# A change to a kernel

A Trainium2 kernel in raw Bass. Each change is traced through the code before it is run; then its result is given, and at the end why.

## The inputs

From the reference program:

~~~python
D_MODEL = 2048
BATCH = 1
SEQ = 256
DEPTH = 1
BLOCK = 128
N_BRANCH = 4
BRANCH_W = D_MODEL // 4
A_HEADS = 4
A_HD = BRANCH_W // (2 * A_HEADS)
B_WIDTH = BRANCH_W
B_BLOCKS = 8
B_CONV = 4
B_C = 8.0
C_HEADS = 4
C_HD = BRANCH_W // C_HEADS
D_HEADS = 8
D_KV = 2
D_GROUP = D_HEADS // D_KV
D_HD = BRANCH_W // D_HEADS
WINDOW = 128
D_FF = -(-8 * D_MODEL // (3 * 256)) * 256
IN_SIZES = (
    2 * A_HEADS * A_HD, 2 * A_HEADS * A_HD, 2 * A_HEADS * A_HD,
    B_WIDTH, B_WIDTH,
    C_HEADS * C_HD, C_HEADS * C_HD, C_HEADS * C_HD, C_HEADS,
    D_HEADS * D_HD, D_KV * D_HD, D_KV * D_HD,
    N_BRANCH * D_MODEL,
)
IN_COLS = sum(IN_SIZES)
RMS_EPS = 1e-6
NEG_INF = -1e30
BLK = 128
EPS = 1e-6
NEG = -1e30
TINY = 1e-30
FORCE = 1e4
A_DILATIONS = (1, 4, 16)
A_WINDOWS = (128, 512, 2048)
A_GROUPS = 3
A_HD_2 = 128
B_HEADS = 16
B_KV = 2
B_REP = B_HEADS // B_KV
B_HD = 64
CMP_LEN = 32
CMP_STRIDE = 16
CMP_HIDDEN = 128
SLC_LEN = 64
N_SEL = 16
WIN = 512
N_BRANCH_2 = 2
def setup_inputs(seed=0):
    out = dict(first_inputs(seed))
    for name, value in second_inputs(seed + 1).items():
        if name != "x":
            out[name + "_2"] = value
    return out
def setup_inputs(seed=0):
    import zlib
    import numpy as np
    out = dict(_drawn_inputs(seed))
    spreads = {}
    factors = {'b_gate': 5.916,
     'diff_lk1': 2.735,
     'diff_lq2': 2.823,
     'diff_subln': 3.683,
     'lru_ba': 8.0,
     'lru_bx': 8.0,
     'swa_sinks': 8.0,
     'norm_ffn': 2.813,
     'norm_mix_2': 6.435,
     'pe_cmp_k_2': 8.0,
     'norm_x_2': 8.0,
     'norm_mem_2': 8.0,
     'norm_ffn_2': 34.68,
     'norm_final_2': 32.313}
    for name, (base, spread) in spreads.items():
        noise = np.random.default_rng([zlib.crc32(name.encode()), seed]).standard_normal(out[name].shape)
        drawn = base * np.exp(spread * noise) if base else spread * noise
        out[name] = jnp.asarray(drawn.astype(out[name].dtype))
    for name, factor in factors.items():
        out[name] = (out[name] * factor).astype(out[name].dtype)
    return out
~~~

## The kernel

This version passes the check below. Parts that the changes do not touch are left out, as marked.

~~~python
from contextlib import ExitStack, contextmanager
from collections import defaultdict
import math
import numpy as np
import concourse.bass as bass
from concourse import mybir
F32 = mybir.dt.float32
BF16 = mybir.dt.bfloat16
F32R = mybir.dt.float32r
I32 = mybir.dt.int32
U32 = mybir.dt.uint32
ALU = mybir.AluOpType
ACT = mybir.ActivationFunctionType
AX = mybir.AxisListType
P = 128
D = 2048
T = 256
KC = D // P
DFF = 5632
FT = DFF // P
NEG = -1e30
EPS = 1e-6
LAM_INIT = 0.8 - 0.6 * math.exp(-0.0)
RING = 4
HW = D // 2
BRANCHES = 4
N_KEYS = 128
TOPK = 16
HALF = N_KEYS // 2
C_CMP = 15
PARAMS = {}
# ... lines 32 to 41 left out
N_PARAMS = _at
SLOPE_A, SLOPE_D, SLOPE_DIL, SLOPE_B = 0, 4, 12, 24
A_Q, A_K, A_V, B_X, B_G, C_Q, C_K, C_V, D_Q, D_K, D_V, GATES = 0, 4, 8, 12, 16, 20, 24, 28, 32, 36, 37, 38
Q2, K2, V2, BQ2, BKV2, GATES2 = 0, 12, 24, 36, 44, 50
def weight_stream():
    full = D
    s = []
    def rows(name, tensor, at, n):
        s.append((name + "_a", 1, [(tensor, at + k, 0, full) for k in range(2)]))
        if n > 4:
            s.append((name, n // 4 - 1, [(tensor, at + 2 + k, 4, full) for k in range(4)]))
        s.append((name + "_z", 1, [(tensor, at + n - 2 + k, 0, full) for k in range(2)]))
# ... lines 54 to 72 left out
    for half in range(2):
        e = half * HALF
        s.append((f"u{half}", HALF // 8, [("expert_u_2", e + k, 8, full) for k in range(8)]))
        rows(f"v{half}", "expert_v_2", e, HALF)
    return s
class Counts:
    def __init__(self, engine, sems, found):
        self.engine, self.sems, self.found = engine, sems, found
        self.n = defaultdict(int)
        self.turn, self.per, self.last = None, {}, None
        self.held = {}
    def at(self, key, more=0):
        v = self.n[key] + more
        per = self.per.get(key, 0)
        return v if self.turn is None or not per else self.turn * per + v
    def up(self, key):
        self.n[key] += 1
        self.last = key
        return self.sems[key], 1
    def next(self, key, unit=1):
        self.n["got " + key] += 1
        v = self.at("got " + key)
        return self.sems[key], v * unit
    def own(self):
        return self.sems[self.last], self.at(self.last)
    @contextmanager
    def loop(self, name, eng, turns):
        if self.engine == "PE":
            self.last = None
        if self.last is not None:
            eng.wait_ge(*self.own())
        if turns == 1:
            yield 0
            return
        start = dict(self.n)
        self.per, self.held, self.last = LOOP_COUNTS.get(self.engine + " " + name, {}), {}, None
        with eng.Fori(0, turns) as i:
            self.turn = i
            yield i
            if self.last is not None and self.engine != "PE":
                eng.wait_ge(*self.own())
        added = {k: v - start.get(k, 0) for k, v in self.n.items() if v != start.get(k, 0)}
        if added != self.per:
            self.found[self.engine + " " + name] = added
        for k, v in added.items():
            self.n[k] = start.get(k, 0) + turns * v
        self.turn, self.per, self.held = None, {}, {}
def hold(eng, sem, value):
    if not isinstance(value, int) or value > 0:
        eng.wait_ge(sem, value)
LOOP_COUNTS = {
    "PE mix": {"full_a0": 4, "begun": 40, "full_a1": 4, "full_a2": 4, "full_a3": 4, "full_v4": 4, "full_v6": 4, "full_v7": 4, "full_v5": 4},
    "PE out": {"begun": 8, "got xkl_ready": 4},
    "PE ffn": {"full_a0": 1, "begun": 8, "full_a1": 1, "full_v4": 1, "full_v5": 1},
    "PE down": {"begun": 8, "got xkl_ready": 4},
    "PE mix2": {"full_a0": 4, "begun": 24, "full_a1": 4, "full_v4": 4, "full_v5": 4},
    "PE out2": {"begun": 8, "got xkl_ready": 4},
    "PE mem_kv": {"full_h0": 2, "begun": 4, "full_h1": 2, "full_a2": 2},
    "PE pq": {"full_a0": 2, "begun": 8, "full_a1": 2, "full_v2": 2},
    "PE route0": {"full_v2": 2, "full_v3": 2, "full_v4": 2, "full_v5": 2, "got oh_ready": 16, "got lr_ready": 16},
    "PE u0": {"full_a0": 4, "begun": 16, "full_a1": 4},
    "PE v0": {"begun": 8, "got xkl_ready": 4},
    "PE route1": {"full_a2": 2, "full_a3": 2, "full_a4": 2, "full_a5": 2, "got oh_ready": 16, "got lr_ready": 16},
    "PE u1": {"full_a0": 4, "begun": 16, "full_a1": 4},
    "PE v1": {"begun": 8, "got xkl_ready": 4},
    "ACT mix": {"hi": 40, "got land0": 5, "got land1": 5, "got land2": 5, "got land3": 5, "free_a1": 4, "free_a2": 4, "free_a3": 4, "free_a0": 4, "gate_ready": 4},
    "ACT out": {"hi": 8, "got land0": 1, "got land1": 1, "got land2": 1, "got land3": 1, "xkh_ready": 4},
    "ACT ffn": {"hi": 8, "got land0": 1, "got land1": 1, "got land2": 1, "got land3": 1, "free_a1": 1, "free_a0": 1, "gate_ready": 2},
    "ACT down": {"hi": 8, "got land0": 1, "got land1": 1, "got land2": 1, "got land3": 1, "xkh_ready": 4},
    "ACT mix2": {"hi": 24, "got land0": 3, "got land1": 3, "got land2": 3, "got land3": 3, "free_a1": 4, "free_a0": 4, "gate_ready": 4},
    "ACT out2": {"hi": 8, "got land0": 1, "got land1": 1, "got land2": 1, "got land3": 1, "xkh_ready": 4},
    "ACT mem_kv": {"hi": 4, "got land0": 1, "got land1": 1, "got land2": 1, "got land3": 1, "free_a2": 2, "got full_h0": 2, "half": 4, "got full_h1": 2},
    "ACT pq": {"hi": 8, "got land0": 1, "got land1": 1, "got land2": 1, "got land3": 1, "free_a1": 2, "free_a0": 2},
    "ACT route0": {"free_a2": 1, "free_a3": 1},
    "ACT u0": {"hi": 16, "got land0": 2, "got land1": 2, "got land2": 2, "got land3": 2, "free_a1": 4, "free_a0": 4},
    "ACT v0": {"hi": 8, "got land0": 1, "got land1": 1, "got land2": 1, "got land3": 1, "xkh_ready": 4},
    "ACT route1": {"free_a2": 2, "free_a3": 2, "free_a4": 2, "free_a5": 2},
    "ACT u1": {"hi": 16, "got land0": 2, "got land1": 2, "got land2": 2, "got land3": 2, "free_a1": 4, "free_a0": 4, "gate_ready": 8, "got gate_free": 8},
    "ACT v1": {"hi": 8, "got land0": 1, "got land1": 1, "got land2": 1, "got land3": 1, "xkh_ready": 4},
    "DVE mix": {"dve": 12, "lo": 40, "got land0": 5, "got land1": 5, "got land2": 5, "got land3": 5, "free_v6": 4, "free_v7": 4, "got gate_ready": 4, "free_v4": 4, "free_v5": 4},
    "DVE out": {"lo": 8, "got land0": 1, "got land1": 1, "got land2": 1, "got land3": 1, "xkl_ready": 4, "got xkh_ready": 4},
    "DVE ffn": {"lo": 8, "got land0": 1, "got land1": 1, "got land2": 1, "got land3": 1, "got gate_ready": 2, "free_v4": 1, "free_v5": 1},
    "DVE down": {"lo": 8, "got land0": 1, "got land1": 1, "got land2": 1, "got land3": 1, "xkl_ready": 4, "got xkh_ready": 4},
    "DVE mix2": {"dve": 4, "lo": 24, "got land0": 3, "got land1": 3, "got land2": 3, "got land3": 3, "got gate_ready": 4, "free_v4": 4, "free_v5": 4},
    "DVE out2": {"lo": 8, "got land0": 1, "got land1": 1, "got land2": 1, "got land3": 1, "xkl_ready": 4, "got xkh_ready": 4},
    "DVE mem_kv": {"lo": 4, "got land0": 1, "got land1": 1, "got land2": 1, "got land3": 1, "got half": 4, "free_h0": 2, "free_h1": 2},
    "DVE pq": {"lo": 8, "got land0": 1, "got land1": 1, "got land2": 1, "got land3": 1, "free_v2": 2},
    "DVE route0": {"free_v2": 2, "free_v3": 2, "free_v4": 2, "free_v5": 2, "er_ready": 8, "oh_ready": 16},
    "DVE u0": {"dve": 58, "lo": 16, "got land0": 2, "got land1": 2, "got land2": 2, "got land3": 2},
    "DVE v0": {"lo": 8, "got land0": 1, "got land1": 1, "got land2": 1, "got land3": 1, "xkl_ready": 4, "got xkh_ready": 4},
    "DVE route1": {"er_ready": 8, "oh_ready": 16},
    "DVE u1": {"lo": 16, "got land0": 2, "got land1": 2, "got land2": 2, "got land3": 2, "got gate_ready": 8, "gate_free": 8},
    "DVE v1": {"lo": 8, "got land0": 1, "got land1": 1, "got land2": 1, "got land3": 1, "xkl_ready": 4, "got xkh_ready": 4},
    "Pool route0": {"got er_ready": 8, "lr_ready": 16},
    "Pool route1": {"got er_ready": 8, "lr_ready": 16},
}
def build(nc, dram, out):
    found = {}
    stream = weight_stream()
    names = [s[0] for s in stream]
    ctx = ExitStack()
    with ctx:
        S = {}
        def sem(*keys):
            for key in keys:
                S[key] = ctx.enter_context(nc.semaphore(key))
        sem("params_in", "x_in0", "x_in1", "x_in2", "x_in3", "mem_in", "gates_in", "small_in", "keys_in", "mem_normed", "wk_in", "wv_in", "out_done", "table_ready")
        sem(*[f"land{s}" for s in range(RING)])
        sem("hi", "lo", "begun")
        for b in range(8):
            sem(*[f"{what}_{e}{b}" for what in ("full", "free") for e in "av"])
        sem("act", "dve", "pool")
        sem("xh_ready", "xl_ready", "sq_ready", "tmp_ready", "h_ready", "src_ready", "rs_var", "rs_std")
        sem("scored", "exped", "normed", "gate_ready", "gate_free", "conv_ready", "small_hi", "small_lo")
        sem("lru_exp", "lru_m", "lru_s", "lsm_a", "lsm_b", "lsm_c", "cum_ready")
        sem("a_ms", "a_sd", "a_y", "cmp_in", "cmp_hid", "cmp_s", "kv_ready")
        sem("top_m", "top_e", "idx_ready", "lr_ready", "er_ready", "oh_ready", "g_stored", "w1_free", "lam_a", "lam_b", "masks_free", "out_ready", "y_ready", "xkh_ready", "xkl_ready", "kv2_ready")
        sem("spread", "a_ready")
        def sb(name, shape, dt=F32):
            return ctx.enter_context(nc.sbuf_tensor(name, shape, dt))
        ps = ctx.enter_context(nc.psum_tensor("ps", [P, 8, 512], F32))
        hT = sb("hT", [P, KC, T])
        x2 = sb("x2", [P, KC, 2, T], F32R)
        xh, xl = x2[:, :, 0, :], x2[:, :, 1, :]
        raw = sb("raw", [P, RING, D])
        wh = sb("wh", [P, 4, HW], F32R)
        wl = sb("wl", [P, 4, HW], F32R)
        par = sb("par", [P, N_PARAMS])
        ident = sb("ident", [P, P])
        ones = sb("ones", [P, P])
        nd_causal = sb("nd_causal", [P, 2, T])
        nd_cmp = sb("nd_cmp", [P, 2, C_CMP])
        ok_cmp = sb("ok_cmp", [P, 2, C_CMP])
        iota = sb("iota", [P, P])
        iota_hi = sb("iota_hi", [P, P])
        xkh = sb("xkh", [P, 2, T], F32R)
        xkl = sb("xkl", [P, 2, T], F32R)
        rstd = sb("rstd", [P, T])
        small = sb("small", [P, 64])
        nmax = sb("nmax", [P, 8])
        ssum = sb("ssum", [P, 8])
        rinv = sb("rinv", [P, 8])
        arena0 = (nc.sbuf_base + 63) // 64 * 64
        arena_bytes = (nc.sbuf_usable_end - arena0) // 64 * 64 - 64
        def at(name, kb, shape, dt=F32):
            size = int(np.prod(shape[1:])) * (2 if dt == BF16 else 4)
            assert kb * 1024 + size <= arena_bytes, (name, kb, size, arena_bytes)
            return nc.alloc_sbuf_tensor_at(name, shape, dt, offset=arena0 + int(kb * 1024))
        y2 = at("y2", 0, [P, 16, 2, T], F32R)
        yh, yl = y2[:, :, 0, :], y2[:, :, 1, :]
        tmp = at("tmp", 32, [P, KC, T])
        xc = at("xc", 32, [P, 4, T])
        gg = at("gg", 36, [P, 4, T])
        rr = at("rr", 40, [P, 4, T])
        ii = at("ii", 44, [P, 4, T])
        wab = at("wab", 48, [P, 2, 4, P])
        aa = at("aa", 52, [P, 4, T])
        tt = at("tt", 56, [P, 4, T])
        xpad = at("xpad", 69, [P, T + 4])
        pr = at("pr", 32, [P, 4, 2, T])
        pt = at("pt", 40, [P, 4, 512])
        qs = at("qs", 48, [P, 3, T])
        ks = at("ks", 51, [P, 3, T])
        vs = at("vs", 54, [P, 6, 2, P])
        nd2 = at("nd2", 60, [P, 3, 2, T])
        triu = at("triu", 66, [P, 2, T])
        gln = at("gln", 68, [P, P])
        mscr = at("mscr", 71, [P, P])
        ysb = at("ysb", 69, [P, 2, P])
        vt = at("vt", 80, [P, T])
        cumq = at("cumq", 70.25, [P, 32])
        small_w = at("small_w", 71, [P, KC * 48])
        dist_i = at("dist_i", 66, [P, 2, T], I32)
        dist_m = at("dist_m", 68, [P, 2, T], I32)
        mask_f = at("mask_f", 76, [P, 2, T])
        w1 = at("w1", 32, [P, 32, P])
        small_h = at("small_h", 76, [P, KC * 48], F32R)
        small_l = at("small_l", 79, [P, KC * 48], F32R)
        w1v = [at(f"w1v{q}", (12, 28, 50, 56)[q], [P, 8, P]) for q in range(4)]
        narrow = at("narrow", 69, [P, T])
        xw = at("xw", 48, [P, 32, C_CMP])
        kcv = at("kcv", 64, [P, 2, T])
        kd = at("kd", 60, [P, 2, 2, T])
        kcd = at("kcd", 66, [P, 2, 16])
        vcd = at("vcd", 66.5, [P, 2, 64])
        w2 = at("w2", 74, [P, 2, P])
        hid_c = at("hid_c", 66.25, [P, 2, 16])
        sc = at("sc", 67, [P, 2, 2, 16])
        pc = at("pc", 56, [P, 2, 2, P])
        ptc = at("ptc", 58, [P, 2, T])
        bg2 = at("bg2", 75, [P, 2, 48])
        mixT = at("mixT", 32, [P, KC, T])
        gt = at("gt", 48, [P, 8, T])
        mtmp = at("mtmp", 56, [P, T])
        hidT = at("hidT", 0, [P, FT, T])
        gt2 = at("gt2", 48, [P, 2, T])
        memT = at("memT", 0, [P, KC, T])
        kx = at("kx", 56, [P, 4, T])
        vx = at("vx", 60, [P, 4, 2, P])
        yx = at("yx", 64, [P, 4, T])
        ag = at("ag", 0, [P, HALF, T])
        e1t = rstd
        e2t = at("e2t", 64, [P, T])
        gate_parts = at("gate_parts", 65, [P, 3, T], BF16)
        rest = at("rest", 66.5, [P, T])
        oh_l = at("oh_l", 68, [P, 2, 8, P], BF16)
        oh_r = at("oh_r", 72, [P, 2, 8, HALF], BF16)
        oh_g = at("oh_g", 74, [P, 2, 3, 8, HALF], BF16)
        gt3 = at("gt3", 79, [P, 2, T])
        keysT = at("keysT", 82, [P, 2, P])
        qt = at("qt", 80, [P, 2, T])
        svs = at("svs", 48, [P, 8, 4 * P])
        sv = at("sv", 78, [P, 4, P])
        sv2 = at("sv2", 64, [P, 4, P])
        vtop = at("vtop", 66, [P, 4, TOPK])
        itop = at("itop", 66.25, [P, 4, TOPK], U32)
        itf = at("itf", 66.5, [P, 4, TOPK])
        ctop = at("ctop", 66.75, [P, 2, TOPK])
        cidx = at("cidx", 67, [P, 2, TOPK], U32)
        cij = at("cij", 67.25, [P, 2, 2, TOPK], U32)
        cijf = at("cijf", 67.75, [P, 2, 2, TOPK])
        cand = at("cand", 69, [P, 2, 256])
        cand2 = at("cand2", 71, [P, 2, 256])
        eqb = at("eqb", 73, [P, 2, 256])
        etab = at("etab", 75, [P, 3, 2, P])
        def p_col(name, j=0, n=1):
            o, w = PARAMS[name]
            return par[:, o + j:o + j + n]
        def p_dyn(name, j):
            o, w = PARAMS[name]
            return par[:, bass.ds(j + o, 1)]
        def one(ap3):
            return ap3.rearrange("p o t -> p (o t)")
        def dyn(t, j):
            return t[:, j, :] if isinstance(j, int) else one(t[:, bass.ds(j, 1), :])
        route_base = []
        marks = {}
        def routed(eng, half, i, b):
            bank = (b + 2) % 4
            eng.wait_ge(S[f"full_{'va'[half]}{2 + bank}"], i * 2 + (route_base[half][bank] + (b + 2) // 4))
        block = ctx.enter_context(nc.Block())
        @block.sync
        def _(sp):
            k = Counts("SP", S, found)
            sp.dma_start(par[:], dram["params"]).then_inc(S["params_in"], 16)
            for q in range(4):
                c = slice(4 * q, 4 * q + 4)
                sp.dma_start(hT[:, c, :], dram["x"][:, c, :]).then_inc(S[f"x_in{q}"], 16)
            sp.dma_start(wab[:], dram["w_ab"]).then_inc(S["gates_in"], 16)
            sp.dma_start(keysT[:], dram["sub_keys"]).then_inc(S["keys_in"], 16)
            sent = 0
            def send(chunk, turn, ordinal, slot):
                tensor, first, step, width = chunk
                if not isinstance(ordinal, int) or ordinal >= RING:
                    sp.wait_ge(S["hi"], 2 * ordinal - 2 * RING + 2)
                    sp.wait_ge(S["lo"], 2 * ordinal - 2 * RING + 2)
                src = dram[tensor]
                idx = first + (step * turn if step else 0)
                src = src[idx] if isinstance(idx, int) else src[bass.ds(idx, 1)].rearrange("o p w -> (o p) w")
                sp.dma_start(raw[:, slot, 0:width], src).then_inc(S[f"land{slot}"], 16)
            for name, turns, chunks in stream:
                n = len(chunks)
                if turns == 1:
                    for j in range(n):
                        send(chunks[j], 0, sent + j, (sent + j) % RING)
                else:
                    assert n % RING == 0 and sent >= RING
                    with sp.Fori(0, turns) as i:
                        for j in range(n):
                            send(chunks[j], i, i * n + (sent + j), (sent + j) % RING)
                sent += turns * n
            sp.wait_ge(S["out_ready"], 1)
            sp.dma_start(out, tmp[:]).then_inc(S["out_done"], 16)
            sp.wait_ge(S["out_done"], 16)
        @block.tensor
        def _(pe):
            k = Counts("PE", S, found)
            mm = nc.tensor.matmul
            fresh = []
            def reserve(*banks):
                for b in banks:
                    for e in "av":
                        key = f"full_{e}{b}"
                        if k.held.get(key, 0) != k.n[key]:
                            hold(pe, S[f"free_{e}{b}"], k.at(key))
                            k.held[key] = k.n[key]
            def unit():
                pe.wait_ge(S["hi"], k.at("begun", 1))
                pe.wait_ge(S["lo"], k.at("begun", 1))
                return k.n["begun"] % 4
            def high():
                pe.wait_ge(S["hi"], k.at("begun", 1))
                return k.n["begun"] % 4
            def low():
                pe.wait_ge(S["lo"], k.at("begun"))
            def begin(ins, first):
                if first:
                    ins.then_inc(*k.up("begun"))
            def quarter(kc):
                if fresh and kc % 4 == 0:
                    pe.wait_ge(*fresh[kc // 4])
            def tile_T(b, reader="a"):
                reserve(b)
                o = ps[:, b, 0:T]
                for kc0 in range(0, KC, 8):
                    j = high()
                    for kc in range(kc0, kc0 + 8):
                        quarter(kc)
                        c = slice(kc % 8 * P, (kc % 8 + 1) * P)
                        begin(mm(o, wh[:, j, c], xh[:, kc, :], start=kc == 0, stop=False), kc % 8 == 0)
                        mm(o, wh[:, j, c], xl[:, kc, :], start=False, stop=False)
# ... lines 384 to 389 left out
            def turn_V(taken, b):
                reserve(taken, b)
                for i in range(2):
                    m = nc.tensor.transpose(ps[:, b, i * P:(i + 1) * P], vt[:, i * P:(i + 1) * P], ident[:])
                m.then_inc(*k.up(f"full_a{b}"))
# ... lines 395 to 427 left out
            def residual(name, n):
                reserve(*range(8))
                rows(True, False)
                rows(False, False)
                if n > 4:
                    with k.loop(name, pe, n // 4 - 1):
                        for _ in range(4):
                            rows(False, False)
                rows(False, False)
                rows(False, True)
            def sum_squares():
                reserve(0)
                for q in range(4):
                    pe.wait_ge(*k.next("sq_ready"))
                    for kc in range(4 * q, 4 * q + 4):
                        m = mm(ps[:, 0, 0:T], ones[:], tmp[:, kc, :], start=kc == 0, stop=kc == KC - 1)
                m.then_inc(*k.up("full_v0"))
            def normed_x():
                fresh.extend([k.next("xl_ready") for q in range(4)])
# ... lines 447 to 460 left out
            def staged(*banks):
                reserve(*banks)
            def qk(b, q, key, lo=0, hi=P, more=None):
                reserve(b)
                for i in range(2):
                    o = ps[:, b, i * T:(i + 1) * T]
                    m = mm(o, q[lo:hi, i * P:(i + 1) * P], key[lo:hi, :], start=True, stop=more is None)
                    if more is not None:
                        m = more(o)
                m.then_inc(*k.up(f"full_v{b}"))
            BLOCKS = ((0, 0), (1, 0), (1, 1), (0, 1))
            def turn_probs(maps, n_blocks=3):
                for m in maps:
                    reserve(2 + m)
                    for n, (i, kt) in enumerate(BLOCKS[:n_blocks]):
                        ins = nc.tensor.transpose(ps[:, 2 + m, n * P:(n + 1) * P],
                                                  pr[:, m, i, kt * P:(kt + 1) * P], ident[:])
                    ins.then_inc(*k.up(f"full_a{2 + m}"))
            def pv_T(o, v, m, first, last):
                mm(o, v(0), pt[:, m, 0:T], start=first, stop=False, skip_group_check=True)
                return mm(o[:, P:T], v(1), pt[:, m, T:T + P], start=False, stop=last, skip_group_check=True)
# ... lines 482 to 528 left out
            def fox_finish(hh):
                pe.wait_ge(*k.next("normed"))
                turn_probs([0])
                staged(2)
                reserve(6)
                pv_T(ps[:, 6, 0:T], lambda kt: vs[:, hh, kt, :], 0, True, True).then_inc(*k.up("full_v6"))
# ... lines 535 to 543 left out
                def less_cum(o):
                    for st in range(2):
                        m = mm(o, cumq[:, 16 + st:17 + st].to_broadcast([P, P]), triu[:, st, :],
                               start=False, stop=st == 1)
                    return m
# ... lines 549 to 593 left out
            def dil_finish(hh):
                pe.wait_ge(*k.next("normed"))
                turn_probs([0, 1, 2])
                staged(2, 3, 4)
                reserve(6)
                for g in range(3):
                    m = pv_T(ps[:, 6, 0:T], lambda kt: vs[:, 3 * hh + g, kt, :], g, g == 0, g == 2)
                m.then_inc(*k.up("full_v6"))
# ... lines 602 to 712 left out
            def route(b):
                reserve(b)
                for s in range(8):
                    o = ps[:, b, s * HALF:(s + 1) * HALF]
                    for part in range(3):
                        m = mm(o, oh_l[:, b % 2, s, :], oh_g[:, b % 2, part, s, :], start=part == 0, stop=part == 2)
                return m
# ... lines 720 to 722 left out
            with k.loop("pq", pe, 4):
                for h in range(2):
# ... lines 725 to 728 left out
                    for i in range(2):
                        for side in range(2):
                            c = (2 * i + side) * P
                            m = mm(ps[:, 2, c:c + P], qt[:, side, i * P:(i + 1) * P], keysT[:, side, :],
                                   start=True, stop=True)
                    m.then_inc(*k.up("full_v2"))
# ... lines 735 to 744 left out
            with k.loop("route0", pe, 4):
                for b in range(8):
# ... lines 747 to 749 left out
                    route(2 + b % 4).then_inc(*k.up(f"full_v{2 + b % 4}"))
            residual("v0", HALF)
            route_base.append([k.at(f"full_a{2 + b}") for b in range(4)])
            with k.loop("route1", pe, 4):
# ... lines 754 to 758 left out
            with k.loop("u1", pe, 8):
                for b in range(8):
                    tile_T(b % 2)
            residual("v1", HALF)
            sum_squares()
        @block.scalar
        def _(act):
            k = Counts("ACT", S, found)
            f = nc.scalar.activation
            def own():
                act.wait_ge(*k.own())
            def take(b):
                act.wait_ge(S[f"full_a{b}"], k.at(f"free_a{b}", 1))
            def flag(key):
                own()
                f(small[:, 60:61], ones[:, 0:1], ACT.Copy).then_inc(*k.up(key))
            def half(free=False, width=HW):
# ... lines 776 to 781 left out
                c = u % 2 * HW
                f(wh[:, u % 4, 0:width], raw[:, ring, c:c + width], ACT.Copy).then_inc(*k.up("hi"))
            def split(free=False, width=HW):
                half()
                half(free, width)
            def done(b):
                half()
                take(b)
                half(True)
            def done_v(b, count):
                half()
                act.wait_ge(S[f"full_v{b}"], count)
                half(True)
            def xsplit(src, n, begun):
                x = k.n["xkh_ready"] % 2
                hold(act, S["begun"], begun)
                f(xkh[:, x, :], dyn(src, n), ACT.Copy).then_inc(*k.up("xkh_ready"))
            def residual(src, name, n, more=True):
                act.wait_ge(*k.next("src_ready"))
                for j in range(2):
                    xsplit(src, j, k.at("hi", -4))
                if n > 4:
                    with k.loop(name, act, n // 4 - 1) as i:
                        for j in range(4):
                            split()
                            xsplit(src, i * 4 + (2 + j), k.at("hi", -3))
                for j in range(2):
                    split()
                    xsplit(src, n - 2 + j, k.at("hi", -3))
                if more:
                    split()
# ... lines 813 to 827 left out
            def evac(b, dst, scale=None):
                take(b)
                src = ps[:, b, 0:T]
                if scale is None:
                    f(dst, src, ACT.Copy).then_inc(*k.up(f"free_a{b}"))
                else:
                    f(dst, src, ACT.Copy, scale=scale).then_inc(*k.up(f"free_a{b}"))
            def flat(t):
                return t.rearrange("p a b -> p (a b)")
            def exps(maps, joint=False):
                for m in maps:
                    for i in range(2):
                        bias = nmax[:, i:i + 1] if joint else nmax[:, 2 * m + i:2 * m + i + 1]
                        ins = f(pr[:, m, i, :], pr[:, m, i, :], ACT.Exp, bias=bias,
                                accum_out=ssum[:, 2 * m + i:2 * m + i + 1])
                        last = m == maps[-1] and i == 1
                        ins.then_inc(*k.up("exped" if last else "act"))
            def probs_out(maps, n_blocks=3):
                for m in maps:
                    take(2 + m)
                    w = n_blocks * P
                    f(pt[:, m, 0:w], ps[:, 2 + m, 0:w], ACT.Copy).then_inc(*k.up(f"free_a{2 + m}"))
# ... lines 850 to 877 left out
            def diff_out():
                probs_out([0])
                act.wait_ge(*k.next("a_ms"))
                f(small[:, 54:56], small[:, 54:56], ACT.Sqrt).then_inc(*k.up("a_sd"))
# ... lines 882 to 976 left out
            def spread(b, dst):
                for g in range(2):
                    for h in range(2):
                        last = f(dst[64 * h:64 * h + 64, g, :], ps[64 * g:64 * g + 64, b, 0:T], ACT.Copy)
                        last.then_inc(*k.up(f"free_a{b}" if g + h == 2 else "act"))
# ... lines 982 to 1009 left out
            def nsa_out():
                probs_out([0, 1, 2, 3])
                take(7)
                f(flat(ptc[0:C_CMP, :, :]), ps[0:C_CMP, 7, :], ACT.Copy).then_inc(*k.up("free_a7"))
# ... lines 1014 to 1054 left out
            with k.loop("pq", act, 4):
                for h in range(2):
                    for side in range(2):
                        done(side)
                        evac(side, qt[:, side])
            with k.loop("u0", act, 8) as i:
                for j in range(8):
# ... lines 1062 to 1065 left out
            f(etab[:, 2], etab[:, 2], ACT.Exp).then_inc(*k.up("top_e"))
            residual(ag, "v0", HALF)
            for q in range(4):
                act.wait_ge(*k.next("h_ready"))
# ... lines 1070 to 1077 left out
            with k.loop("u1", act, 8):
                for j in range(8):
# ... lines 1080 to 1083 left out
                    flag("gate_ready")
            residual(ag, "v1", HALF, more=False)
            norm(hT, parts=False)
        @block.vector
        def _(dve):
            k = Counts("DVE", S, found)
            v = nc.vector
            def own():
                dve.wait_ge(*k.own())
            def take(b):
                dve.wait_ge(S[f"full_v{b}"], k.at(f"free_v{b}", 1))
            def flag(key):
                own()
                v.memset(small[:, 63:64], 0.0).then_inc(*k.up(key))
            def step(ins):
                ins.then_inc(*k.up("dve"))
                own()
            def half(width=HW):
# ... lines 1102 to 1106 left out
                c = u % 2 * HW
                v.tensor_tensor(wl[:, u % 4, 0:width], raw[:, ring, c:c + width], wh[:, u % 4, 0:width].bitcast(F32),
                                ALU.subtract).then_inc(*k.up("lo"))
            def split(width=HW):
                half()
                half(width)
            def xsplit(src, n):
                x = k.n["xkl_ready"] % 2
                dve.wait_ge(*k.next("xkh_ready"))
                v.tensor_tensor(xkl[:, x, :], dyn(src, n), xkh[:, x, :].bitcast(F32),
                                ALU.subtract).then_inc(*k.up("xkl_ready"))
            def residual(src, name, n, more=True):
                flag("src_ready")
                for j in range(2):
                    xsplit(src, j)
                if n > 4:
                    with k.loop(name, dve, n // 4 - 1) as i:
                        for j in range(4):
                            split()
                            xsplit(src, i * 4 + (2 + j))
                for j in range(2):
                    split()
                    xsplit(src, n - 2 + j)
                if more:
                    split()
                for b in range(8):
                    take(b)
                    h = hT[:, 2 * b:2 * b + 2, :]
                    v.tensor_tensor(h, h, ps[:, b, :].rearrange("p (a t) -> p a t", a=2),
                                    ALU.add).then_inc(*k.up(f"free_v{b}"))
                    if b % 2:
                        flag("h_ready")
            def norm(src, gain, dst=None):
# ... lines 1140 to 1145 left out
                def lower(q):
                    c = slice(4 * q, 4 * q + 4)
                    dve.wait_ge(*k.next("xh_ready"))
                    v.tensor_tensor(xl[:, c, :], tmp[:, c, :], xh[:, c, :].bitcast(F32),
                                    ALU.subtract).then_inc(*k.up("xl_ready"))
                for q in range(4):
                    for kc in range(4 * q, 4 * q + 4):
# ... lines 1153 to 1163 left out
            def slope(i):
                return p_col("slopes", i) if isinstance(i, int) else p_dyn("slopes", i)
            def score(m, mask, slope_col):
                take(2 + m)
                v.scalar_tensor_tensor(pr[:, m], mask, slope_col, ps[:, 2 + m, :].rearrange("p (i s) -> p i s", i=2),
                                       ALU.mult, ALU.add).then_inc(*k.up(f"free_v{2 + m}"))
            def bring_max(n, key="scored"):
                own()
                v.tensor_reduce(nmax[:, 0:2 * n], pr[:, 0:n].rearrange("p m i s -> p (m i) s"), AX.X, ALU.max,
                                negate=True).then_inc(*k.up(key))
            def normalise(n, key="normed"):
                rows = pr[:, 0:n].rearrange("p m i s -> p (m i) s")
                v.tensor_tensor(rows, rows, rinv[:, 0:2 * n].unsqueeze(2).to_broadcast([P, 2 * n, T]),
                                ALU.mult).then_inc(*k.up(key))
            def take_y(b, n, lo=0):
                take(b)
                src = ps[:, b, 0:T]
                step(v.tensor_copy(dyn(yh, n), src))
                v.tensor_tensor(dyn(yl, n), src, dyn(yh, n).bitcast(F32), ALU.subtract).then_inc(*k.up(f"free_v{b}"))
                flag("y_ready")
            dve.wait_ge(S["params_in"], 16)
# ... lines 1185 to 1200 left out
            dve.wait_ge(*k.next("lam_a"))
            step(v.tensor_tensor(small[:, 52:53], small[:, 51:52], small[:, 50:51], ALU.subtract))
            step(v.tensor_scalar(small[:, 52:53], small[:, 52:53], -LAM_INIT, None, ALU.add))
            step(v.tensor_scalar(gln[:], p_col("subln", 0, P), 1.0 - LAM_INIT, None, ALU.mult))
# ... lines 1205 to 1233 left out
            step(v.tensor_copy(yh[:, 4:8, :], tt[:]))
            step(v.tensor_tensor(yl[:, 4:8, :], tt[:], yh[:, 4:8, :].bitcast(F32), ALU.subtract))
            for ct in range(4):
                flag("y_ready")
# ... lines 1238 to 1269 left out
            v.tensor_tensor(small_l[:, 0:4 * KC], p_col("w_cf", 0, 4 * KC), small_h[:, 0:4 * KC].bitcast(F32),
                            ALU.subtract).then_inc(*k.up("small_lo"))
            take(7)
            v.tensor_tensor(small[:, 16:24].rearrange("p (i h) -> p i h", i=2),
# ... lines 1274 to 1281 left out
            step(v.tensor_scalar(small[:, 16:24], small[:, 16:24], 0.0, None, ALU.min))
            v.tensor_tensor(cumq[:, 8:16], small[:, 16:24], small[:, 24:32], ALU.subtract)\
                .then_inc(*k.up("lsm_c"))
            take(7)
# ... lines 1286 to 1390 left out
            v.tensor_tensor(small_l[:], small_w[:], small_h[:].bitcast(F32),
                            ALU.subtract).then_inc(*k.up("small_lo"))
            dve.wait_ge(*k.next("kv_ready"))
            for kv, pe_name in ((0, "pe_k"), (1, "pe_v")):
# ... lines 1395 to 1412 left out
            def softmax_cmp(h0, hh_off):
                s4 = sc[:, :, :, 0:C_CMP]
                ok = ok_cmp[:].unsqueeze(1).to_broadcast([P, 2, 2, C_CMP])
                step(v.tensor_tensor(s4, s4, ok, ALU.mult))
                step(v.tensor_reduce(small[:, 44:48].rearrange("p (a b) -> p a b", a=2), s4, AX.X, ALU.add))
                step(v.tensor_scalar(small[:, 44:48], small[:, 44:48], 1e-30, None, ALU.max))
                step(v.reciprocal(small[:, 44:48], small[:, 44:48]))
            for pair in range(8):
# ... lines 1421 to 1437 left out
                step(v.tensor_tensor(s4, s4, m4.unsqueeze(3).to_broadcast([P, 2, 2, C_CMP]),
                                     ALU.subtract))
                bring_max(4)
                dve.wait_ge(*k.next("exped"))
# ... lines 1442 to 1495 left out
            def own_then_max():
                own()
                v.memset(small[:, 62:63], 0.0).then_inc(*k.up("dve"))
            def first8(rows, vals, n):
                own_then_max()
                for r in range(n):
                    v.max(vals[:, r, 0:8], rows[:, r, :]).then_inc(*k.up("dve"))
                own()
            def without8(rows, scratch, vals, idx, n):
                own_then_max()
                for r in range(n):
                    v.max_index(idx[:, r, 0:8], vals[:, r, 0:8], rows[:, r, :]).then_inc(*k.up("dve"))
                    v.match_replace(scratch[:, r, :], vals[:, r, 0:8], rows[:, r, :], -3e38).then_inc(*k.up("dve"))
                own()
            def next8(scratch, vals, idx, n):
                own_then_max()
                for r in range(n):
                    v.max(vals[:, r, 8:16], scratch[:, r, :]).then_inc(*k.up("dve"))
                own_then_max()
                for r in range(n):
                    v.max_index(idx[:, r, 8:16], vals[:, r, 8:16], scratch[:, r, :]).then_inc(*k.up("dve"))
                own()
            def pairs(a, b, op, out):
                for i in range(2):
                    v.tensor_tensor(out[:, i, :].rearrange("p (s t) -> p s t", s=TOPK),
                                    a(i).unsqueeze(2).to_broadcast([P, TOPK, TOPK]),
                                    b(i).unsqueeze(1).to_broadcast([P, TOPK, TOPK]), op).then_inc(*k.up("dve"))
                own()
            def numbers(side, h):
                pairs(lambda i: cijf[:, side, i, :], lambda i: iota[:, 0:TOPK], ALU.is_equal, eqb)
                for i in range(2):
                    e = eqb[:, i, :].rearrange("p (s t) -> p s t", s=TOPK)
                    v.tensor_tensor(e, e, itf[:, 2 * i + side, :].unsqueeze(1).to_broadcast([P, TOPK, TOPK]),
                                    ALU.mult).then_inc(*k.up("dve"))
                own()
                for i in range(2):
                    v.tensor_reduce(etab[:, side, i, bass.ds(h * TOPK, TOPK)],
                                    eqb[:, i, :].rearrange("p (s t) -> p s t", s=TOPK), AX.X, ALU.add)\
                        .then_inc(*k.up("dve"))
                own()
            def search(part, h):
                if part == 0:
                    v.tensor_copy(sv[:].rearrange("p r c -> p (r c)"), dyn(svs, h)).then_inc(*k.up("dve"))
                    first8(sv, vtop, 4)
                elif part == 1:
                    without8(sv, sv2, vtop, itop, 4)
                elif part == 2:
                    next8(sv2, vtop, itop, 4)
                elif part == 3:
                    v.tensor_copy(itf[:], itop[:]).then_inc(*k.up("dve"))
                    pairs(lambda i: vtop[:, 2 * i, :], lambda i: vtop[:, 2 * i + 1, :], ALU.add, cand)
                    first8(cand, ctop, 2)
                elif part == 4:
                    without8(cand, cand2, ctop, cidx, 2)
                elif part == 5:
                    next8(cand2, ctop, cidx, 2)
                    v.tensor_tensor(etab[:, 2, :, bass.ds(h * TOPK, TOPK)], ctop[:],
                                    ctop[:, :, 0:1].to_broadcast([P, 2, TOPK]), ALU.subtract).then_inc(*k.up("dve"))
                    v.tensor_scalar(cij[:, 0], cidx[:], 4, None, ALU.logical_shift_right).then_inc(*k.up("dve"))
                    v.tensor_scalar(cij[:, 1], cidx[:], 15, None, ALU.bitwise_and).then_inc(*k.up("dve"))
                    own()
                    step(v.tensor_copy(cijf[:], cij[:]))
                else:
                    numbers(part - 6, h)
            def one_hots(keys, n, b):
                tok = bass.ds(n, 8)
                v.tensor_tensor(oh_r[:, b], keys[:, 0:HALF].unsqueeze(1).to_broadcast([P, 8, HALF]),
                                e1t[:, tok].unsqueeze(2).to_broadcast([P, 8, HALF]), ALU.is_equal)\
                    .then_inc(*k.up("er_ready"))
                v.tensor_tensor(oh_l[:, b], iota[:].unsqueeze(1).to_broadcast([P, 8, P]),
                                e2t[:, tok].unsqueeze(2).to_broadcast([P, 8, P]), ALU.is_equal)\
                    .then_inc(*k.up("oh_ready"))
                dve.wait_ge(S["er_ready"], k.at("er_ready"))
                v.tensor_tensor(oh_g[:, b, 2], oh_r[:, b], gate_parts[:, 2, tok].unsqueeze(2).to_broadcast([P, 8, HALF]),
                                ALU.mult).then_inc(*k.up("oh_ready"))
            with k.loop("u0", dve, 8) as h:
                for j in range(8):
                    split()
                    search(j, h)
            dve.wait_ge(*k.next("a_ready"))
            flag("top_m")
            dve.wait_ge(*k.next("top_e"))
            weights = etab[:, 2].rearrange("p i (h s) -> p (i h) s", s=TOPK)
            step(v.tensor_reduce(small[:, 20:36], weights, AX.X, ALU.add))
            step(v.reciprocal(small[:, 20:36], small[:, 20:36]))
            step(v.tensor_tensor(weights, weights, small[:, 20:36].unsqueeze(2).to_broadcast([P, 16, TOPK]),
                                 ALU.mult))
            flag("idx_ready")
            for n, dst in enumerate((e1t, e2t)):
                take(3 + n)
                v.tensor_copy(dst[:], ps[:, 3 + n, 0:T]).then_inc(*k.up(f"free_v{3 + n}"))
            take(5)
            v.tensor_copy(rest[:], ps[:, 5, 0:T]).then_inc(*k.up("free_v5"))
            own()
            for part in range(3):
                step(v.tensor_copy(gate_parts[:, part, :], rest[:]))
                if part < 2:
                    step(v.tensor_tensor(rest[:], rest[:], gate_parts[:, part, :], ALU.subtract))
            with k.loop("route0", dve, 4) as i:
                def weigh(b):
                    take(2 + b % 4)
                    a = ag[:, :, bass.ds(i * 64 + 8 * b, 8)]
                    v.tensor_tensor(a, a, ps[:, 2 + b % 4, :].rearrange("p (s e) -> p e s", s=8), ALU.mult)\
                        .then_inc(*k.up(f"free_v{2 + b % 4}"))
                for b in range(8):
                    one_hots(iota, i * 64 + 8 * b, b % 2)
                    if b:
                        weigh(b - 1)
                weigh(7)
            residual(ag, "v0", HALF)
            split()
            with k.loop("route1", dve, 4) as i:
                for b in range(8):
                    routed(dve, 1, i, b)
                    one_hots(iota_hi, i * 64 + 8 * b, b % 2)
            dve.wait_ge(*k.next("g_stored"))
            for b in range(2):
                flag("gate_free")
            with k.loop("u1", dve, 8) as i:
                for j in range(8):
                    b = j % 2
                    split()
                    dve.wait_ge(*k.next("gate_ready"))
                    a = dyn(ag, i * 8 + j)
                    v.tensor_tensor(a, a, gt3[:, b, :], ALU.mult).then_inc(*k.up("gate_free"))
            residual(ag, "v1", HALF, more=False)
            norm(hT, "norm_final_2", tmp)
            flag("out_ready")
        @block.gpsimd
        def _(pool):
            k = Counts("Pool", S, found)
            g = nc.gpsimd
            def select(t, fill, base, pattern, mult, op=ALU.is_ge):
                pool.wait_ge(*k.own())
                g.affine_select(out=t, in_=t, compare_op=op, fill=fill, base=base, pattern=pattern,
                                channel_multiplier=mult).then_inc(*k.up("pool"))
            g.memset(ident[:], 1.0).then_inc(*k.up("pool"))
            select(ident[:], 0.0, 0, [[-1, P]], 1, ALU.is_equal)
            g.memset(ones[:], 1.0).then_inc(*k.up("pool"))
            g.iota(iota[:], [[1, P]], base=0, channel_multiplier=0,
                   allow_small_or_imprecise_dtypes=True).then_inc(*k.up("pool"))
            g.iota(iota_hi[:], [[1, P]], base=HALF, channel_multiplier=0,
                   allow_small_or_imprecise_dtypes=True).then_inc(*k.up("pool"))
            dist = [[-P, 2], [1, T]]
            g.iota(nd_causal[:], dist, base=0, channel_multiplier=-1,
                   allow_small_or_imprecise_dtypes=True).then_inc(*k.up("pool"))
            select(nd_causal[:], NEG, 0, [[P, 2], [-1, T]], 1)
            g.iota(nd_cmp[:], [[-P, 2], [16, C_CMP]], base=31, channel_multiplier=-1,
                   allow_small_or_imprecise_dtypes=True).then_inc(*k.up("pool"))
            select(nd_cmp[:], NEG, -31, [[P, 2], [-16, C_CMP]], 1)
            g.memset(ok_cmp[:], 1.0).then_inc(*k.up("pool"))
            select(ok_cmp[:], 0.0, -31, [[P, 2], [-16, C_CMP]], 1)
            g.iota(nd2[:, 0], dist, base=0, channel_multiplier=-1,
                   allow_small_or_imprecise_dtypes=True).then_inc(*k.up("pool"))
            select(nd2[:, 0], NEG, 0, [[P, 2], [-1, T]], 1)
            select(nd2[:, 0], NEG, 127, [[-P, 2], [1, T]], -1)
            g.memset(nd2[:, 1], 0.0).then_inc(*k.up("pool"))
            select(nd2[:, 1], NEG, 0, [[P, 2], [-1, T]], 1)
            g.memset(triu[:], 1.0).then_inc(*k.up("pool"))
            select(triu[:], 0.0, 0, [[-P, 2], [1, T]], -1)
            pool.wait_ge(*k.own())
            g.memset(rstd[:, 0:1], 0.0).then_inc(S["table_ready"], 1)
            pool.wait_ge(S["masks_free"], 1)
            for j in range(3):
                g.iota(nd2[:, j], dist, base=0, channel_multiplier=-1,
                       allow_small_or_imprecise_dtypes=True).then_inc(*k.up("pool"))
                select(nd2[:, j], NEG, 0, [[P, 2], [-1, T]], 1)
            select(nd2[:, 0], NEG, P, [[-P, 2], [1, T]], -1)
            pool.wait_ge(*k.own())
            g.iota(dist_i[:], [[P, 2], [-1, T]], base=0, channel_multiplier=1).then_inc(S["table_ready"], 1)
            loads = [("dil", 0, small_w[:], dram["w_bgate"], "small_in"), ("dil", 0, w2[:], dram["w_cmp2"], "small_in"),
                     ("nsa_kv", 1, w1[:], dram["w_cmp1"][0], "wk_in")]
            loads += [("nsa_kv", 1, w1v[q][:], dram["w_cmp1"][1][:, 8 * q:8 * q + 8, :], "wv_in") for q in range(4)]
            loads += [("mem", 2, memT[:], dram["mem"], "mem_in")]
            for phase, free, dst, src, landed in loads:
                if free:
                    pool.wait_ge(S["w1_free"], free)
                g.dma_start(dst, src).then_inc(S[landed], 16)
            for half in range(2):
                with k.loop(f"route{half}", pool, 4) as i:
                    for b in range(8):
                        tok, row = bass.ds(i * 64 + 8 * b, 8), oh_r[:, b % 2]
                        pool.wait_ge(*k.next("er_ready"))
                        routed(pool, half, i, b)
                        for part in range(2):
                            g.tensor_tensor(oh_g[:, b % 2, part], row, gate_parts[:, part, tok].unsqueeze(2)
                                            .to_broadcast([P, 8, HALF]), ALU.mult).then_inc(*k.up("lr_ready"))
    return found
def _tiles(w):
    w = np.asarray(w)
    n = w.shape[1] // P
    return np.ascontiguousarray(w.reshape(w.shape[0] // P, P, n, P).transpose(2, 1, 0, 3)).reshape(n, P, w.shape[0])
def _feature_major(a):
    return np.ascontiguousarray(np.asarray(a).reshape(T, KC, P).transpose(2, 1, 0))
def layout(x):
    x = {k: np.asarray(v) for k, v in x.items()}
    w_in, w_in2 = x["w_in"][0], x["w_in_2"][0]
    cf, bg = 4096, 6400
    arrays = {
        "x": _feature_major(x["x"][0]),
        "mem": _feature_major(x["mem_2"][0]),
        "w_in": _tiles(np.concatenate([w_in[:, :cf], w_in[:, cf + 4:]], axis=1)),
        "w_branch": np.ascontiguousarray(
            x["w_branch"][0].reshape(BRANCHES, 4, P, KC, P).transpose(3, 2, 0, 1, 4)).reshape(KC, P, D),
        "w_out": x["w_out"][0].reshape(KC, P, D),
        "w_ffn_gate": _tiles(x["w_ffn_gate"][0]),
        "w_ffn_up": _tiles(x["w_ffn_up"][0]),
        "w_ffn_down": x["w_ffn_down"][0].reshape(FT, P, D),
        "w_in_2": _tiles(np.concatenate([w_in2[:, :bg], w_in2[:, bg + 48:]], axis=1)),
        "w_up_2": _tiles(np.concatenate([x["w_up_a_2"][0], x["w_up_b_2"][0]], axis=0)),
        "w_out_2": x["w_out_2"][0].reshape(KC, P, D),
        "w_xq_2": _tiles(x["w_xq_2"][0]),
        "w_xkv_2": _tiles(x["w_xkv_2"][0]),
        "w_xo_2": x["w_xo_2"][0].reshape(4, P, D),
        "w_pq_2": _tiles(x["w_pq_2"][0]),
        "expert_u_2": np.ascontiguousarray(
            x["expert_u_2"][0].reshape(N_KEYS, P, KC, P).transpose(0, 3, 2, 1)).reshape(N_KEYS, P, D),
        "expert_v_2": x["expert_v_2"][0].reshape(N_KEYS, P, D),
        "sub_keys": np.ascontiguousarray(np.stack([x["sub_keys1_2"][0].T, x["sub_keys2_2"][0].T], axis=1)),
    }
    blocks = np.zeros((P, 2, 4, P), np.float32)
    for g, name in enumerate(("lru_wa", "lru_wx")):
        for n in range(8):
            o = 64 * (n % 2)
            blocks[o:o + 64, g, n // 2, o:o + 64] = x[name][0, n]
    arrays["w_ab"] = blocks
    arrays["w_bgate"] = np.ascontiguousarray(w_in2[:, bg:bg + 48].reshape(KC, P, 48).transpose(1, 0, 2)).reshape(P, -1)
    cmp1 = np.stack([x["w_cmp_k1_2"][0], x["w_cmp_v1_2"][0]]).reshape(2, 32, 64, P).transpose(0, 2, 1, 3)
    arrays["w_cmp1"] = np.concatenate([cmp1, cmp1], axis=1)
    cmp2 = np.stack([x["w_cmp_k2_2"][0], x["w_cmp_v2_2"][0]], axis=1)
    arrays["w_cmp2"] = np.concatenate([cmp2, cmp2], axis=2)
    def col(v):
        return v.reshape(-1, P).T
    def row(v):
        return np.broadcast_to(v.reshape(1, -1), (P, v.size))
    def alibi(n):
        return (2.0 ** (-8.0 * np.arange(1, n + 1) / n)).astype(np.float32)
    def pe_cols(v):
        return np.concatenate([v.T, v.T], axis=0)
    parts = {
        "norm_mix": col(x["norm_mix"][0]), "norm_ffn": col(x["norm_ffn"][0]), "norm_final": col(x["norm_final"]),
        "norm_mix_2": col(x["norm_mix_2"][0]), "norm_x_2": col(x["norm_x_2"][0]),
# ... lines 1738 to 1749 left out
def kernel(**inputs):
# ... lines 1751 to 1754 left out
    dram = {name[3:]: nc.dram_tensor(name, a.shape, F32, kind="ExternalInput").ap() for name, a in arrays.items()}
    out = nc.dram_tensor("out", (P, KC, T), F32, kind="ExternalOutput").ap()
# ... lines 1757 to 1761 left out
~~~

## The check

Each version is built for the chip and then run in the instruction-level simulator with its race detector on. The run must end, and the outputs must be finite and agree with the reference within bounds. A version can fail by a data race, a semaphore race, a deadlock, NaN or inf, wrong values, a read of memory that it has not written, or a refusal by the build. The simulator fills memory that was never written with NaN and refuses most reads of bytes that still belong to an earlier tile.

## Change 1, to the kernel above

~~~diff
--- before.py
+++ after.py
@@ -190,9 +190,14 @@
         sem("spread", "a_ready")
         def sb(name, shape, dt=F32):
             return ctx.enter_context(nc.sbuf_tensor(name, shape, dt))
+        def place(name, rest, period):
+            skip = (rest - nc.sbuf_base) % period
+            if skip:
+                sb("skip_" + name, [P, skip // 4])
         ps = ctx.enter_context(nc.psum_tensor("ps", [P, 8, 512], F32))
         hT = sb("hT", [P, KC, T])
         x2 = sb("x2", [P, KC, 2, T], F32R)
+        place("raw", 64, 128)
         xh, xl = x2[:, :, 0, :], x2[:, :, 1, :]
         raw = sb("raw", [P, RING, D])
         wh = sb("wh", [P, 4, HW], F32R)
@@ -205,6 +210,7 @@
         ok_cmp = sb("ok_cmp", [P, 2, C_CMP])
         iota = sb("iota", [P, P])
         iota_hi = sb("iota_hi", [P, P])
+        place("xk", 0, 128)
         xkh = sb("xkh", [P, 2, T], F32R)
         xkl = sb("xkl", [P, 2, T], F32R)
         rstd = sb("rstd", [P, T])
@@ -212,7 +218,7 @@
         nmax = sb("nmax", [P, 8])
         ssum = sb("ssum", [P, 8])
         rinv = sb("rinv", [P, 8])
-        arena0 = (nc.sbuf_base + 63) // 64 * 64
+        arena0 = nc.sbuf_base + -nc.sbuf_base % 128
         arena_bytes = (nc.sbuf_usable_end - arena0) // 64 * 64 - 64
         def at(name, kb, shape, dt=F32):
             size = int(np.prod(shape[1:])) * (2 if dt == BF16 else 4)
@@ -279,8 +285,8 @@
         oh_r = at("oh_r", 72, [P, 2, 8, HALF], BF16)
         oh_g = at("oh_g", 74, [P, 2, 3, 8, HALF], BF16)
         gt3 = at("gt3", 79, [P, 2, T])
-        keysT = at("keysT", 82, [P, 2, P])
-        qt = at("qt", 80, [P, 2, T])
+        keysT = at("keysT", 81, [P, 2, P])
+        qt = at("qt", 66, [P, 2, T])
         svs = at("svs", 48, [P, 8, 4 * P])
         sv = at("sv", 78, [P, 4, P])
         sv2 = at("sv2", 64, [P, 4, P])
~~~

### Trace

1. Hunks in order.
- A helper `place(name, rest, period)` allocates a filler when `nc.sbuf_base` has the wrong remainder.
- `place("raw", 64, 128)` acts before `raw`, `wh` and `wl`; `place("xk", 0, 128)` acts before `xkh` and `xkl`.
- `arena0` is rounded up to 128 instead of 64.
- `keysT` moves from 82 KiB to 81 KiB, and `qt` from 80 KiB to 66 KiB, both as arena offsets. No semaphore, PSUM bank or loop count changes.

2. Fillers. Could a filler put an operand at an illegal address? A skip stays below 128 bytes and holds `skip // 4` fp32 values. The named tensors follow the allocator, and all their views are taken from handles. Even if the allocator rounds a filler up, element alignment is kept. `x2` is already allocated when the first filler comes, so its views `xh` and `xl` are unaffected. Nothing reads a filler, so no unwritten bytes are consumed. This closes.

3. Space. The printed persistent tensors without `par` are hT 16384, x2 32768, raw 32768, wh and wl 32768, ident and ones 1024, nd_causal 2048, the two cmp tables 240, iotas 1024, xkh and xkl 4096, rstd 1024, small 256, and 96 for the rest: 124496 bytes. `par` is `N_PARAMS` wide, and its total is in lines left out, so the full sum cannot be formed. The comparison still can. The old highest arena end was keysT, 82 + 1 = 83 KiB. The new highest is 82 KiB, from `small_l` and `keysT`. That frees 1024 bytes, against two fillers below 128 each and at most 64 bytes more rounding. Modest allocator padding still fits, so the `assert` in `at` is not the suspect.

4. `qt` at 66. It is [P,2,256] fp32, 2048 bytes, so it covers 66..68. Live neighbours around `pq` are `yx` 64..68 before it, and `vtop`, `itop`, `itf`, `ctop`, `cidx`, `cij`, `cijf` (66..68.25) after it. Could ACT's `evac(side, qt[:, side])` hit a live `yx`? The printed residual helpers feed src through `xsplit` on ACT and DVE; PE consumes those copies, `full_*` reaches DVE, and the following norm feeds the next `tile_T`. ACT waits for `full_a0` or `full_a1` in `take` before writing, so it follows that chain. The exact call for `yx` is left out.

5. Could `search` in `u0` write `vtop` while PE still reads `qt`? PE's last `mm(ps[:, 2, c:c + P], qt[...], keysT...)` carries `full_v2`; DVE's loop counts `free_v2: 2` per trip, 8 in all over four trips, so DVE takes every group before `u0`. The first `first8(sv, vtop, 4)` comes later on DVE. `svs` is 48..64 and does not reach `qt`. This closes on printed counts.

6. `keysT` at 81. It is [P,2,128] fp32, 1024 bytes, covering 81..82. It is written once, near the start of the SP block: `sp.dma_start(keysT[:], dram["sub_keys"]).then_inc(S["keys_in"], 16)`. It is read in `pq`, near the end. Everything written to 81..82 in between matters.
- `vt` is 80..81: it stops exactly below.
- `gt3` is 79..81: it stops there too.
- `sv` is 78..80: clear.
- `small_h` is 76..79: clear.
- `small_l` is [P, 16*48], 768 elements, 3072 bytes: 79..82. It overlaps all of `keysT`.

7. Is the last third of `small_l` really written? The first use writes `small_l[:, 0:4 * KC]`, 64 elements, 79..79.25: no overlap. The later one is `v.tensor_tensor(small_l[:], small_w[:], small_h[:].bitcast(F32), ALU.subtract)`, the full 768 columns. Elements 512..767 land on `keysT`. At the old place 82..83 they missed it.

8. What orders that DVE write after the keys DMA? Its semaphore is `keys_in`, and no printed DVE line waits on it; the printed waits there are `params_in`, `lam_a`, `take(7)` and the like. DVE does observe `land*` from later DMAs on SP's queue, but the Trainium skill's DMA page states that completion is not FIFO per issuing engine: a later DMA's full count says nothing of an earlier one. The consumer's `keys_in` wait must be in the lines around `pq` left out, after the `small_l` write. So two writes to 81..82 are unordered.

9. If the DMA lands first, as it would in time, `keysT` holds low parts of the gate weights when PE forms the route scores. Expert choice would then be wrong, finite output. No reload of `sub_keys` is printed.

10. Weighing. The overlap is certain. The unordered write pair is met at DVE's full `small_l` write, well before the scores are used, so a data race is forecast first. Wrong values is the runner-up, if an unseen line orders the DMA before that write. The `qt` move and the fillers appear sound.

Verdict before the run: it fails with a data race (chance of passing: 3 in 100).

### Result

The version read memory that it had not written, or went out of bounds.

~~~text
RuntimeError: Attempt to read data for sbuf tensor keysT_111 (id: 90) accessed memory that's potentially conflicting with
  - small_l_77 (line 226, 
~~~

## Trying a fix

Steps 6, 7 and 9 found it: the cut message's `keysT_111` and `small_l_77` are the overlap at 81..82 KiB. A repair can deliver the keys after the gate weights' last use; Pool's `w1_free` count 2 likely marks that, and the lower arena end stays.

~~~diff
--- before.py
+++ after.py
@@ -326,5 +326,4 @@
                 sp.dma_start(hT[:, c, :], dram["x"][:, c, :]).then_inc(S[f"x_in{q}"], 16)
             sp.dma_start(wab[:], dram["w_ab"]).then_inc(S["gates_in"], 16)
-            sp.dma_start(keysT[:], dram["sub_keys"]).then_inc(S["keys_in"], 16)
             sent = 0
             def send(chunk, turn, ordinal, slot):
@@ -1673,5 +1672,5 @@
                      ("nsa_kv", 1, w1[:], dram["w_cmp1"][0], "wk_in")]
             loads += [("nsa_kv", 1, w1v[q][:], dram["w_cmp1"][1][:, 8 * q:8 * q + 8, :], "wv_in") for q in range(4)]
-            loads += [("mem", 2, memT[:], dram["mem"], "mem_in")]
+            loads += [("mem", 2, memT[:], dram["mem"], "mem_in"), ("mem", 2, keysT[:], dram["sub_keys"], "keys_in")]
             for phase, free, dst, src, landed in loads:
                 if free:
~~~

The late load rewrites 81..82 after `small_l` is dead, and no later printed tile covers it. `memT` already needs `w1_free` 2 to follow the uses of `y2`, likely after the gate matmuls. `keys_in` still totals 16 and the arena ends at 82 KiB. Risks: a left-out wait on `keys_in` standing early would deadlock, or `w1_free` 2 might not order the last `small_l` read. The unseen `qt` ordering around `yx` remains. Chance of passing: 80 in 100.

The patched version passed the check.

The pass bears out the overlap and that the new load neither deadlocks nor meets live bytes. That `w1_free` 2 comes late enough, and that no wait on `keys_in` stands too early, were guesses at left-out lines. The patch cures the fault; the patched version was not run on a chip. It gives up the early keys load. Moving `keysT` to 82 also clears the overlap, but whether that fits beside the fillers is not shown.

## Why change 1 failed

The deciding rule is the check as stated: the simulator refuses most reads of bytes that still belong to an earlier tile, and PE's matmul read of `keysT` is one of them. Before the change the keys lay above the end of every other arena tile, so one early load could last until `pq`.

A chip would be harmed too (not run): with the keys landed before the DVE write, as their early issue makes likely, the scores are formed from low parts of `w_bgate`, and no reload is printed.

The trace in hindsight. Steps 6 and 7 reached the true overlap, and their sizes hold on a recount. Step 4 has a slip that does not bear on the result: `cijf` starts at 67.75 and takes 256 bytes, so its group ends at 68, not 68.25.

Step 8 went wrong: "So two writes to 81..82 are unordered." It rested on no printed DVE line waiting on `keys_in`, although much of the DVE block is left out and an order may also pass through another engine. It also overstated the DMA page, whose example is a later DMA that runs on fewer engines. By that page each engine's increment lands only after that engine's earlier writes, and a 128-partition load runs on all 16 engines, so on a chip the full `land*` count of a later `raw` load does put the keys' write first. Step 10 then ranked this possible race above a certain event. The message shows no race.

Step 9 came close and took the wrong turn: it let PE compute with the foreign bytes and forecast finite wrong output. The check refuses such a read, so wrong values could not be the runner-up in the simulator.

Step 10's view that the `qt` move and the fillers are sound fits the result: the patched version keeps both and passed.

To carry over. When a hand-placed tile that is loaded once and read late is moved, list every tile whose byte range meets the new place and is written between load and read. If one is certain to be written there, weigh the refused read before a possible race.
